# A change to a kernel

A Trainium2 kernel in Tile. Each change is traced through the code before it is run; then its result is given, and at the end why.

## The inputs

From the reference program:

~~~python
D_MODEL = 1024
BATCH = 1
SEQ = 256
DEPTH = 2
CHUNK = 64
Q_BLOCK = 128
N_GROUPS = 4
GROUP_WIDTH = D_MODEL // N_GROUPS
D_MIX = N_GROUPS * GROUP_WIDTH
HEAD_DIM = 64
N_HEADS_G = GROUP_WIDTH // HEAD_DIM
DIFF_D = HEAD_DIM // 2
Q_LORA = 256
KV_LORA = 128
QK_NOPE = 64
QK_ROPE = 32
V_HEAD = HEAD_DIM
ROPE_THETA = 10000.0
IDX_HEADS = 8
IDX_DIM = 32
TOPK_MAX = 256
BAND_CHUNKS = 8
REL_CLIP = 128
D_FF = 2816
N_EXPERTS = 8
TOP_K = 2
D_FF_EXPERT = 3584
N_DENSE = (DEPTH + 1) // 2
N_MOE = DEPTH // 2
EPS = 1e-6
IN_LAYOUT = (
    ('a_q', N_HEADS_G * 2 * DIFF_D), ('a_k', N_HEADS_G * 2 * DIFF_D), ('a_v', N_HEADS_G * 2 * DIFF_D),
    ('b_qd', Q_LORA), ('b_kvd', KV_LORA), ('b_kr', QK_ROPE),
    ('c_q', GROUP_WIDTH), ('c_k', GROUP_WIDTH), ('c_v', GROUP_WIDTH),
    ('c_qi', IDX_HEADS * IDX_DIM), ('c_ki', IDX_DIM), ('c_wi', IDX_HEADS),
    ('d_q', GROUP_WIDTH), ('d_k', GROUP_WIDTH), ('d_v', GROUP_WIDTH),
)
_drawn_inputs = setup_inputs
def setup_inputs(seed: int = 0) -> dict:
    key = jax.random.key(seed)
    ks = jax.random.split(key, 24)
    h = N_HEADS_G
    def nrm(k, shape, fan_in, s=1.0):
        return jax.random.normal(k, shape, jnp.float32) * (s * fan_in ** -0.5)
    def gain(k, shape):
        return 1.0 + 0.1 * jax.random.normal(k, shape, jnp.float32)
    return {
        'x': jax.random.normal(ks[0], (BATCH, SEQ, D_MODEL), jnp.float32),
        'c': jax.random.normal(ks[1], (BATCH, D_MODEL), jnp.float32),
        'ada_w': nrm(ks[2], (DEPTH, D_MODEL, 6 * D_MODEL), D_MODEL, 0.5),
        'ada_b': 0.02 * jax.random.normal(ks[3], (DEPTH, 6 * D_MODEL), jnp.float32),
        'mix_norm_g': gain(ks[4], (DEPTH, D_MODEL)),
        'ffn_norm_g': gain(ks[5], (DEPTH, D_MODEL)),
        'w_in': nrm(ks[6], (DEPTH, D_MODEL, D_IN), D_MODEL),
        'w_out': nrm(ks[7], (DEPTH, D_MIX, D_MODEL), D_MIX),
        'diff_lambda': 0.1 * jax.random.normal(ks[8], (DEPTH, 4, DIFF_D), jnp.float32),
        'diff_norm_g': gain(ks[9], (DEPTH, 2 * DIFF_D)),
        'mla_q_norm_g': gain(ks[10], (DEPTH, Q_LORA)),
        'mla_kv_norm_g': gain(ks[11], (DEPTH, KV_LORA)),
        'mla_w_uq': nrm(ks[12], (DEPTH, Q_LORA, h * (QK_NOPE + QK_ROPE)), Q_LORA),
        'mla_w_ukv': nrm(ks[13], (DEPTH, KV_LORA, h * (QK_NOPE + V_HEAD)), KV_LORA),
        'band_rel_bias': 0.2 * jax.random.normal(ks[14], (DEPTH, h, 2 * REL_CLIP + 1), jnp.float32),
        'ffn_w1': nrm(ks[15], (N_DENSE, D_MODEL, D_FF), D_MODEL),
        'ffn_w3': nrm(ks[16], (N_DENSE, D_MODEL, D_FF), D_MODEL),
        'ffn_w2': nrm(ks[17], (N_DENSE, D_FF, D_MODEL), D_FF),
        'moe_router': nrm(ks[18], (N_MOE, D_MODEL, N_EXPERTS), D_MODEL),
        'moe_w1': nrm(ks[19], (N_MOE, N_EXPERTS, D_MODEL, D_FF_EXPERT), D_MODEL),
        'moe_w3': nrm(ks[20], (N_MOE, N_EXPERTS, D_MODEL, D_FF_EXPERT), D_MODEL),
        'moe_w2': nrm(ks[21], (N_MOE, N_EXPERTS, D_FF_EXPERT, D_MODEL), D_FF_EXPERT),
        'final_norm_g': gain(ks[22], (D_MODEL,)),
    }
def setup_inputs(seed=0):
    import zlib
    import numpy as np
    out = dict(_drawn_inputs(seed))
    spreads = {}
    factors = {'diff_lambda': 3.77, 'mla_q_norm_g': 8.0, 'mla_kv_norm_g': 3.902, 'band_rel_bias': 3.832}
    for name, (base, spread) in spreads.items():
        noise = np.random.default_rng([zlib.crc32(name.encode()), seed]).standard_normal(out[name].shape)
        drawn = base * np.exp(spread * noise) if base else spread * noise
        out[name] = __import__('jax').numpy.asarray(drawn.astype(out[name].dtype))
    for name, factor in factors.items():
        out[name] = (out[name] * factor).astype(out[name].dtype)
    return out
~~~

## The kernel

This version passes the check below. Parts that the changes do not touch are left out, as marked.

~~~python
import math
from contextlib import ExitStack, nullcontext
import numpy as np
import concourse.bass as bass
import concourse.tile as tile
from concourse import mybir
from concourse._compat import with_exitstack
F32 = mybir.dt.float32
F32R = mybir.dt.float32r
BF = mybir.dt.bfloat16
I32 = mybir.dt.int32
U32 = mybir.dt.uint32
# ... lines 13 to 16 left out
P = 128
T = 256
D = 1024
KC = 8
# ... lines 21 to 30 left out
def trunk(ctx, tc, I, out):
    nc = tc.nc
    pe, act, dve, pool = nc.tensor, nc.scalar, nc.vector, nc.gpsimd
    const = ctx.enter_context(tc.tile_pool(name="const", bufs=1))
    ring = ctx.enter_context(tc.tile_pool(name="ring", bufs=NRAW))
    half = ctx.enter_context(tc.tile_pool(name="half", bufs=NHALF))
    main = ctx.enter_context(tc.tile_pool(name="main", bufs=1))
    ps = ctx.enter_context(tc.tile_pool(name="ps", bufs=1, space=PSUM))
    def bank(tag):
        return ps.tile([P, 512], F32, name=tag, tag=tag, bufs={"pj": 4, "sc": 2, "tp": 2}[tag])
    act.preload_act_table_set("natural_log_exp_and_others")
    def load(src, a, b):
        raw = ring.tile([P, 2048], F32, name="raw")
        v = raw[:, :a * b].rearrange("p (a b) -> p a b", a=a)
        nc.sync.dma_start(v, src)
        return v
    def after(inst):
        return tc.issue_after(inst.ins) if inst is not None else nullcontext()
    class Split:
        def __init__(self, v, a, b, late=(None, None)):
            self.per = max(1, 1024 // b)
            self.parts = []
            for k in range(0, a, self.per):
                n = min(self.per, a - k)
                hi = half.tile([P, 1024], F32R, name="hi")[:, :n * b].rearrange("p (a b) -> p a b", a=n)
                lo = half.tile([P, 1024], F32R, name="lo")[:, :n * b].rearrange("p (a b) -> p a b", a=n)
                with after(late[1]):
                    act.copy(hi, v[:, k:k + n])
                with after(late[0]):
                    dve.tensor_sub(lo, v[:, k:k + n], hi.bitcast(F32))
                self.parts.append((hi, lo))
# ... lines 62 to 64 left out
    def load_split(src, a, b, late=(None, None)):
        return Split(load(src, a, b), a, b, late)
    def rows(w, r0, nk, c0, c1):
        return w[r0:r0 + nk * P, c0:c1].rearrange("(k p) n -> p k n", p=P)
    class Acc:
        def __init__(self, tag):
            self.t = bank(tag)
            self.first = True
        def mm(self, o, lhsT, rhs, stop=False):
            pe.matmul(o, lhsT, rhs, start=self.first, stop=stop, skip_group_check=True)
            self.first = False
        def mm3(self, o, s, m, stop=False):
            self.mm(o, s[0], m[0])
            self.mm(o, s[0], m[1])
            self.mm(o, s[1], m[0], stop)
    def put_split(hi, lo, src):
        act.copy(hi, src)
        dve.tensor_sub(lo, src, hi.bitcast(F32))
    sm = const.tile([P, N_S], F32)
    nc.sync.dma_start(sm, I["small"])
    ident = const.tile([P, P], F32)
    nc.sync.dma_start(ident, I["ident"])
    x_raw = load(I["x"].rearrange("b (t p) d -> p (b t) d", p=P), 2, D)
    cz = main.tile([P, KC, T], F32, name="oTl")[:, :, :64]
# ... lines 89 to 99 left out
    dve.memset(mean, 1.0 / D)
# ... lines 101 to 105 left out
    dve.tensor_copy(ident_b, ident)
# ... lines 107 to 110 left out
    class Ada:
# ... lines 112 to 118 left out
        def add(self, m, z, w, stop):
            first = self.acc is None
            if first:
                self.acc = bank(self.tag)[:, :P]
# ... lines 123 to 126 left out
        def finish(self):
            l, c = self.l, self.chunks
            e = main.tile([P, 512], F32, name="rs")[:, :P]
            act.copy(e, self.acc)
            t = bank(self.tag)[:, :P]
            pe.transpose(t, e, ident)
# ... lines 133 to 141 left out
    class Beside:
# ... lines 143 to 146 left out
        def step(self):
            l, m, kh = self.todo.pop(0)
            w = load(rows(I["ada_w"][l], kh * 512, 4, m * 512, m * 512 + 512), 4, 512)
            if kh == 0:
                if len(self.sums) == 2:
                    self.flush()
                self.sum = main.tile([P, 512], F32, name="ada", bufs=2)
# ... lines 154 to 158 left out
            if kh == 1:
                self.sums.append((l, m, self.sum))
        def flush(self):
            l, m, v = self.sums.pop(0)
            b = bank(self.tag)
# ... lines 164 to 166 left out
            act.copy(v[:, :P], b[:, :P])
            pe.transpose(b[:, P:2 * P], v[:, :P], ident)
            a = S_AB + 48 * l + 4 * m
            dve.tensor_add(mods[l][:, m], b[:, P:2 * P:32], sm[:, a:a + 4])
        def upto(self, l, m):
            while self.todo and self.todo[0][:2] < (l, m):
                self.step()
            while self.sums and self.sums[0][:2] < (l, m):
                self.flush()
    beside = Beside([(0, m) for m in range(4, 12)] + [(1, m) for m in range(12)])
    def fill(n=1):
        for _ in range(n):
            if beside.todo:
                beside.step()
    def mod(l, i):
        return mods[l].rearrange("p m j -> p (m j)")[:, 8 * i:8 * i + 8]
    xT = main.tile([P, KC, T], F32, name="xT")
    for t in range(2):
        for g in range(2):
            b = bank("tp").rearrange("p (k f) -> p k f", k=4)
            for k in range(4):
                pe.transpose(b[:, k], x_raw[:, t, (4 * g + k) * P:(4 * g + k + 1) * P], ident)
            dve.tensor_copy(xT[:, 4 * g:4 * g + 4, t * P:(t + 1) * P], b)
    def rsqrt(o, ms, n, f=1.0):
        u = main.tile([P, 2 * T], F32, name="rs")
        y, w = u[:, :n], u[:, T:T + n]
        act.activation(w, ms, AF.Ln, bias=epst, scale=f)
        act.activation(y, w, AF.Exp, scale=-0.5)
        dve.scalar_tensor_tensor(w, ms, EPS / f, y, op0=ALU.add, op1=ALU.mult)
        dve.scalar_tensor_tensor(w, w, -0.5 * f, y, op0=ALU.mult, op1=ALU.mult)
        dve.scalar_tensor_tensor(o, w, 1.5, y, op0=ALU.add, op1=ALU.mult)
    class Stats:
# ... lines 199 to 205 stand in the diff
                self.ms.mm(self.ms.t[:, t:t + 1], sq[:, t * P:t * P + P], mean, self.n == self.nk)
        def tokens(self):
            o = main.tile([P, 2], F32, name="rtok", bufs=2)
            rsqrt(o, self.ms.t[:, :2], 2, 8.0 / self.nk)
            return o
        def rstd(self, o=None, tag=None):
            o = self.tokens() if o is None else o
            b = bank(tag or self.tag)[:, :T]
            for t in range(2):
                pe.matmul(b[:, t * P:t * P + P], o[:, t:t + 1].to_broadcast([P, P]), ident, start=True, stop=True)
# ... lines 216 to 222 stand in the diff
        A = main.tile([P, 8], F32, name="modA", bufs=2)
        gain(A, l, gcol, isc, 0, 8)
        return A
    def gain(A, l, gcol, isc, a, b):
        return dve.scalar_tensor_tensor(A[:, a:b], mod(l, isc)[:, a:b], 1.0, sm[:, gcol + a:gcol + b], op0=ALU.add,
                                        op1=ALU.mult)
    def modulate(l, gcol, ish, isc, ts, hi, lo, edge, by_parts=False):
        A, B = main.tile([P, 8], F32, name="modA", bufs=2), mod(l, ish)
        for k, t in enumerate(ts):
            if k % 4 == 0:
# ... lines 233 to 239 stand in the diff
            if k == EDGE and not by_parts:
                edge[:] = b, a
    def halves():
        return (main.tile([P, KC, T], F32R, name=n) for n in ("hnh", "hnl"))
    st = Stats(KC)
    for k in range(KC):
        st.add(xT[:, k])
    xn = main.tile([P, KC, T], F32, name="oTh")
    xn = list(scaled(st.rstd(), xn))
    def run(steps):
        for _ in steps:
            pass
    def ada(chunks):
        a = Ada(0, chunks, "sc")
        while a.todo:
            a.step()
    C = {}
    def constants_in(wk):
        cst = load(I["cst"].rearrange("p (a n) -> p a n", a=1), 1, N_C)[:, 0]
        alibi = wk.tile([P, 4, T], BF, name="alibi")
        dve.tensor_copy(alibi.rearrange("p h s -> p (h s)"), cst[:, C_ALIBI:C_ALIBI + 1024])
        mask = wk.tile([P, T], F32, name="mask")
        dve.tensor_copy(mask, cst[:, C_MASK:C_MASK + T])
        rope = wk.tile([P, T], F32, name="rope")
        dve.tensor_copy(rope, cst[:, C_ROPE:C_ROPE + T])
        tri_b = const.tile([P, P], BF)
        dve.tensor_copy(tri_b, cst[:, C_TRI:C_TRI + P])
# ... lines 267 to 271 left out
    def mixer(l, wk, ts):
# ... lines 273 to 283 left out
        def project(c0, c1, per, jobs, late=()):
            a = 0
            while a < KC:
# ... lines 287 to 289 left out
                for acc, o, kind, col in jobs:
                    for k in range(n):
                        last = a + k == KC - 1
                        if kind == "fm":
                            acc.mm3(o, w(k, col, col + P), hx(a + k), last)
                        else:
                            t = int(kind[2:])
                            acc.mm3(o, hx(a + k, t * P, t * P + P), w(k, col, col + 256), last)
# ... lines 298 to 303 left out
        def v_out(name, acc):
            v = wk.tile([P, 2, 256], F32, name=name)
            act.copy(v, half2(acc))
            return v
        oTh = main.tile([P, KC, T], F32R, name="oTh")
        oTl = main.tile([P, KC, T], F32R, name="oTl")
        def attend(g, qk, ncomp, bias, v, rowed=False, extra=None, coef=None, post=None):
            for qt in range(2):
# ... lines 312 to 319 left out
                for banks in turns:
                    accs = []
                    for js in banks:
                        acc = Acc("sc")
                        s = acc.t[:, :len(js) * n].rearrange("p (j n) -> p j n", n=n)
                        if extra is not None:
                            extra(acc, s, qt, js, off, n)
                        accs.append((acc, s))
# ... lines 328 to 330 left out
                    for (acc, s), js in zip(accs, banks):
                        w = len(js)
                        nm = wk.tile([P, 4], F32, name="nm", bufs=4)[:, :w]
                        pr = wk.tile([P, 512], F32, name="pr", bufs=4)[:, :w * n].rearrange("p (j n) -> p j n", n=n)
                        for i, j in enumerate(js):
                            dve.tensor_tensor_reduce(pr[:, i], s[:, i], bias(qt, j, off, n), scale=-1.0, scalar=-LOWEST,
                                                     op0=ALU.add, op1=ALU.min, accum_out=nm[:, i:i + 1])
                        for i, j in enumerate(js):
                            act.activation(pr[:, i], pr[:, i], AF.Exp, scale=-1.0, bias=nm[:, i:i + 1],
                                           accum_out=sums[:, j:j + 1])
                            probs[j] = pr[:, i]
                rs = wk.tile([P, 8], F32, name="rsum", bufs=2)
                dve.reciprocal(rs[:, :ncomp], sums[:, :ncomp])
                if coef is not None:
                    dve.tensor_scalar_mul(rs[:, 1:8:2], rs[:, 1:8:2], coef)
                    for h in range(4):
                        dve.tensor_scalar_mul(probs[2 * h], probs[2 * h], rs[:, 2 * h:2 * h + 1])
                        dve.scalar_tensor_tensor(probs[2 * h], probs[2 * h + 1], rs[:, 2 * h + 1:2 * h + 2],
                                                 probs[2 * h], op0=ALU.mult, op1=ALU.add)
                    probs = probs[0::2]
                else:
                    for h in range(4):
                        if g == 1:
                            pool.tensor_scalar(probs[h], probs[h], rs[:, h:h + 1], 0.0, op0=ALU.mult, op1=ALU.add)
                        else:
                            dve.tensor_scalar_mul(probs[h], probs[h], rs[:, h:h + 1])
                pts = []
                for sb in range(qt + 1):
                    b = bank("tp").rearrange("p (h n) -> p h n", h=4)
                    for h in range(4):
                        pe.transpose(b[:, h], probs[h][:, sb * P:sb * P + P], ident)
                    pt = wk.tile([P, 4, P], F32, name="pt", bufs=2)
                    act.copy(pt, b)
                    pts.append(pt)
                ob = bank("tp")[:, :256].rearrange("p (c n) -> p c n", c=2)
# ... lines 366 to 372 left out
                if post is not None:
                    ob = post(ob)
                put_split(*(x[:, 2 * g:2 * g + 2, qt * P:qt * P + P] for x in (oTh, oTl)), ob)
        def qk64(q, k):
            def f(acc, o, qt, h, n):
                r = 64 * (h % 2)
                acc.mm(o, q[r:r + 64, h // 2, qt * P:qt * P + P], k[r:r + 64, h // 2, :n], True)
            return f
        def pair(c0, names, scale=1.0):
# ... lines 382 to 386 left out
            if names[0] is None:
# ... lines 388 to 391 left out
        def mixed(c0, name, late=()):
# ... lines 393 to 403 left out
        steps_c, steps_b = mixed(1696, "cv", (4,)), mixed(512, "va", (0, 4) if l == 0 else ())
# ... lines 405 to 411 left out
        started.append(True)
# ... lines 413 to 432 left out
        raw = ring.tile([P, 2048], F32, name="raw")[:, :KC * 72].rearrange("p (k n) -> p k n", k=KC)
        nc.sync.dma_start(raw[:, :, :40], rows(w_in, 0, KC, 2208, 2248))
        nc.sync.dma_start(raw[:, :, 40:], rows(w_in, 0, KC, 1152, 1184))
        for k0 in range(0, KC, 4):
            w2_ = []
            for n in ("hi", "lo"):
                w2_.append(half.tile([P, 1024], F32R, name=n)[:, :512].rearrange("p (k n) -> p k n", k=4))
            hi, lo = w2_
            for (o0, o1), (s0, s1) in (((0, 64), (0, 64)), ((64, 96), (40, 72)), ((96, 112), (56, 72)),
                                       ((112, 128), (40, 56))):
                put_split(hi[:, :, o0:o1], lo[:, :, o0:o1], raw[:, k0:k0 + 4, s0:s1])
            for k in range(4):
                sk.mm3(sk.t[:, :T], (hi[:, k], lo[:, k]), hx(k0 + k), k0 + k == KC - 1)
        ki = wk.tile([P, T], F32, name="ki")
        for r in range(4):
            act.copy(ki[32 * r:32 * r + 32], sk.t[:32, :T])
# ... lines 449 to 453 left out
        b = bank("tp")[:, :128].rearrange("p (t n) -> p t n", t=2)
        for t in range(2):
            pe.transpose(b[:, t], kw[:, t * P:t * P + P], ident[:64, :64])
        dve.tensor_copy(wi, b[:, :, 32:40])
        sel = []
        def indexer():
            for qt in range(2):
# ... lines 461 to 464 left out
                for h0 in range(0, 8, per):
                    s = bank("sc").rearrange("p (j n) -> p j n", j=per)
# ... lines 467 to 480 left out
                sel.append(sl)
        def group_c():
            cq, ck = pair(1184, ("cq", "ck"), 0.125)
            def slopes(acc, s, qt, js, off, n):
                acc.mm(s, ident_b, alibi[:, js.start:4:js.step, off:off + n])
            return lambda: attend(2, qk64(cq, ck), 4, lambda qt, j, off, n: sel[qt], cv, rowed=True, extra=slopes)
        def group_d():
            rel = [wk.tile([P, 2, T], F32, name="rel", tag=n) for n in ("qnh", "qnl")]
            for i in range(2):
                nc.sync.dma_start(rel[i], I["rel"][l][:, 2 * i:2 * i + 2])
            dq, dk = pair(2248, ("dq", "dk"), 0.125)
            adv = Acc("pj")
            run(project(2760, 3016, 8, [(adv, half2(adv)[:, 0], "tm0", 0), (adv, half2(adv)[:, 1], "tm1", 0)]))
            vd = v_out("vd", adv)
            return lambda: attend(3, qk64(dq, dk), 4, lambda qt, j, off, n: rel[j // 2][:, j % 2, off:off + n], vd, rowed=True)
        def group_b():
            run(steps_b)
            va, aqd = got["va"]
            qd = wk.tile([P, 2, T], F32, name="qd")
            act.copy(qd, half2(aqd))
            ab = Acc("pj")
            run(project(1024, 1152, 8, [(ab, half2(ab)[:, 0], "fm", 0)]))
            kvd = wk.tile([P, 1, T], F32, name="kvd")
            act.copy(kvd, half2(ab)[:, 0:1])
            qnh = wk.tile([P, 2, T], F32R, name="qnh")
            qnl = wk.tile([P, 2, T], F32R, name="qnl")
            kvh = wk.tile([P, 1, T], F32R, name="kvh")
            kvl = wk.tile([P, 1, T], F32R, name="kvl")
            qg = wk.tile([P, 2], F32, name="qg")
            dve.tensor_scalar_mul(qg, sm[:, S_QG + 2 * l:S_QG + 2 * l + 2], 96.0 ** -0.5)
            for src, nk, gain, dh, dl in ((qd, 2, qg, qnh, qnl), (kvd, 1, sm[:, S_KG + l:S_KG + l + 1], kvh, kvl)):
                st = Stats(nk)
                for k in range(nk):
# ... lines 514 to 520 stand in the diff
        def group_b2(qnh, qnl, kvh, kvl):
            wq_raw = load(I["mla_w_uq"][l].rearrange("(k p) n -> p k n", p=P), 2, 384)
            uqh = half.tile([P, 1024], F32R, name="hi").rearrange("p (k h n) -> p k h n", k=2, h=4)
            uql = half.tile([P, 1024], F32R, name="lo").rearrange("p (k h n) -> p k h n", k=2, h=4)
            for k in range(2):
                w4 = wq_raw[:, k].rearrange("p (h n) -> p h n", h=4)
                for (o0, o1), (s0, s1) in (((0, 96), (0, 96)), ((96, 112), (80, 96)), ((112, 128), (64, 80))):
                    put_split(uqh[:, k, :, o0:o1], uql[:, k, :, o0:o1], w4[:, :, s0:s1])
            ukv = load_split(I["mla_w_ukv"][l].rearrange("(k p) n -> p k n", p=P), 1, 512)
            qb = wk.tile([96, 4, T], F32, name="qb")
            kb = wk.tile([96, 4, T], F32, name="kb")
            def turn(dst, src, nh):
                t1, t2 = (wk.tile([P, 512], F32, name="rl", bufs=2).rearrange("p (h n) -> p h n", h=2) for _ in range(2))
                dve.tensor_mul(t1[64:96, :nh], src[64:96], rope[64:96, None, :].to_broadcast([32, nh, T]))
                dve.tensor_mul(t2[64:96, :nh], src[96:128], rope[96:128, None, :].to_broadcast([32, nh, T]))
                dve.tensor_add(dst, t1[64:96, :nh], t2[64:96, :nh])
            kr = wk.tile([P, T], F32, name="kr")[:, None, :]
            turn(kr[64:96], krs[:, None, :], 1)
            act.copy(kb[64:96], kr[64:96].to_broadcast([32, 4, T]))
            for h0 in range(0, 4, 2):
                a = Acc("pj")
                for h in range(2):
                    for k in range(2):
                        a.mm3(half2(a)[:, h], (uqh[:, k, h0 + h], uql[:, k, h0 + h]), (qnh[:, k], qnl[:, k]), k == 1)
                act.copy(qb[:64, h0:h0 + 2], half2(a)[:64])
                turn(qb[64:96, h0:h0 + 2], half2(a), 2)
            for h0 in range(0, 4, 2):
                a = Acc("pj")
                for h in range(2):
                    a.mm3(half2(a)[:, h], ukv(0, (h0 + h) * P, (h0 + h) * P + P), (kvh[:, 0], kvl[:, 0]), True)
                act.copy(kb[:64, h0:h0 + 2], half2(a)[:64])
            a = Acc("pj")
            uv = tuple(u.rearrange("p (h n) -> p h n", h=4)[:, :, 64:] for u in ukv(0, 0, 512))
            for t in range(2):
                a.mm3(half2(a)[:, t].rearrange("p (h n) -> p h n", h=4),
                      (kvh[:, 0, t * P:t * P + P], kvl[:, 0, t * P:t * P + P]), uv, True)
            vb = v_out("vb", a)
            def qk_b(acc, o, qt, h, n):
                acc.mm(o, qb[:, h, qt * P:qt * P + P], kb[:, h, :n], True)
            return lambda: attend(1, qk_b, 4, masked, vb)
        def group_a(va):
            aq, aks = pair(0, (None, "aks"))
            spread(aq, 32.0 ** -0.5)
            def qk_a(acc, o, qt, j, n):
                acc.mm(o, mq[:, j, qt * P:qt * P + P], aks[:, j // 4, :n], True)
            def post_a(ob):
                o2 = wk.tile([P, 512], F32, name="rl", bufs=2)
                sq, r = o2[:, :256], o2[:, 256:]
                act.activation(sq, ob.rearrange("p c n -> p (c n)"), AF.Square)
                ms = bank("tp")[:, :256]
                pe.matmul(ms, blocks, sq, start=True, stop=True)
# ... lines 572 to 594 left out
        return oTh, oTl
    def add_gated(ys, gate, tag):
        st = Stats(KC, tag)
        for k in range(KC):
            dve.scalar_tensor_tensor(xT[:, k], ys[k], gate[:, k:k + 1], xT[:, k], op0=ALU.mult, op1=ALU.add)
            st.add(xT[:, k])
            yield st, k
    def normed(steps):
        for st, _ in steps:
            pass
        return scaled(st.rstd())
    def mix_out(l, oTh, oTl):
        accs = [Acc("pj") for _ in range(4)]
        ys = [accs[k // 2].t[:, (k % 2) * T:(k % 2) * T + T] for k in range(KC)]
        order = [1, 0, 3, 2]
        for i, g in enumerate(order):
            w = load_split(rows(I["w_out"][l], g * 256, 2, 0, D), 2, D)
            for k in range(2):
                for d in range(KC):
                    accs[d // 2].mm3(ys[d], w(k, d * P, d * P + P), (oTh[:, 2 * g + k], oTl[:, 2 * g + k]),
                                     i == 3 and k == 1)
        return add_gated(ys, mod(l, 2), "tp")
    def dense(l, wk, ts):
        (hh, hl), edge = halves(), []
        run(modulate(l, S_FG + 8 * l, 3, 4, ts, hh, hl, edge))
        accs = [Acc(t) for t in ("sc", "sc", "tp", "tp")]
# ... lines 621 to 624 left out
        def hidden(s):
# ... lines 626 to 630 left out
            for f in range(2):
                acc = Acc("pj")
                for i, w in enumerate((a, b)):
                    for k in range(KC):
                        acc.mm3(acc.t[:, i * T:i * T + T], w(k, f * P, f * P + P), (hh[:, k], hl[:, k]), k == KC - 1)
                u = wk.tile([P, 512], F32, name="pr", bufs=4)
                s1, gg = u[:, :T], u[:, T:]
                last = act.activation(s1, acc.t[:, :T], AF.Silu)
# ... lines 639 to 641 left out
                dve.tensor_mul(gg, acc.t[:, T:], s1)
                put_split(gh[:, f], gl[:, f], gg)
                gs[s].append((gh[:, f], gl[:, f]))
        def down(s):
            c = load_split(rows(w2, s * 256, 2, 0, D), 2, D)
            for f in range(2):
                for d in range(KC):
                    accs[d // 2].mm3(ys[d], c(f, d * P, d * P + P), gs[s][f], s == nst - 1 and f == 1)
# ... lines 650 to 656 left out
        return add_gated(ys, mod(l, 5), "pj")
    with tc.tile_pool(name="wk", bufs=1) as wk:
# ... lines 659 to 662 left out
        ts = normed(mix_out(0, *o))
# ... lines 664 to 668 left out
def moe(tc, I, out, L):
    nc = tc.nc
    pe, act, dve, pool = nc.tensor, nc.scalar, nc.vector, nc.gpsimd
    (ring, main, bank, Acc, load, Split, rows, put_split, beside, after, gains, mod, mix_out, o, xT, ident, epst, sm) = (
        L[n] for n in "ring main bank Acc load Split rows put_split beside after gains mod mix_out o xT ident epst sm".split())
# ... lines 674 to 676 left out
    queue, loaded, turns = [], [], [0]
    def wants(kind, e, c):
        w = I["moe_" + kind][0, e]
        for i in range(2):
            if kind == "w2":
                queue.append((rows(w, c * 512 + i * 256, 2, 0, D), 2, D))
            else:
                queue.append((rows(w, i * 512, 4, c * 512, c * 512 + 512), 4, 512))
    wants("w1", 0, 0)
    wants("w3", 0, 0)
    for i, (e, c) in enumerate(steps):
        if i + 1 < len(steps):
            wants("w1", *steps[i + 1])
            wants("w3", *steps[i + 1])
        wants("w2", e, c)
    def ahead(n):
        while len(loaded) < n and queue:
            src, a, b = queue.pop(0)
            if turns[0] % (NRAW + MORE) in BESIDE:
                v = mk.tile([P, 2048], F32, name="more", bufs=MORE).rearrange("p (a b) -> p a b", a=a)
                nc.sync.dma_start(v, src)
            else:
                v = load(src, a, b)
            turns[0] += 1
            loaded.append((v, a, b))
    def take(late=(None, None)):
        ahead(1)
        return Split(*loaded.pop(0), late)
# ... lines 705 to 725 stand in the diff
            r = k % 4
# ... lines 727 to 733 stand in the diff
            pe.transpose(lt[:, t].rearrange("p q m -> p (q m)"), lge[:, t * P:t * P + P], ident)
        lo_ = mk.tile([P, 2, NE], F32, name="lo_")
        for t in range(2):
            dve.tensor_reduce(lo_[:, t], lt[:, t].rearrange("p q m -> p m q")[:, :NE], AX.X, ALU.add)
        rtok = st.tokens()
        rstd = st.rstd(rtok, "pj")
        acc = mk.tile([P, 2, D], F32, name="acc")
        for t in range(2):
            for g in range(2):
                b = bank("sc").rearrange("p (k f) -> p k f", k=4)
                for k in range(4):
                    pe.transpose(b[:, k], xT[:, 4 * g + k, t * P:(t + 1) * P], ident)
                act.copy(acc[:, t, g * 512:g * 512 + 512], b.rearrange("p k f -> p (k f)"))
        for t in range(2):
            dve.scalar_tensor_tensor(lo_[:, t], lo_[:, t], rtok[:, t:t + 1], lbs, op0=ALU.mult, op1=ALU.add)
        m8 = mk.tile([P, 2, 8], F32, name="m8")
        ix = mk.tile([P, 2, 8], U32, name="ix")
        ixf = mk.tile([P, 2, 8], F32, name="ixf")
        for t in range(2):
            dve.max(m8[:, t], lo_[:, t])
            dve.max_index(ix[:, t], m8[:, t], lo_[:, t])
        dve.tensor_copy(ixf, ix)
        oh = mk.tile([P, 2, 2, NE], F32, name="oh")
        for t in range(2):
            for i in range(2):
                dve.tensor_scalar(oh[:, t, i], iota[:, :NE], ixf[:, t, i:i + 1], None, op0=ALU.is_equal)
        S = mk.tile([P, 2, NE], F32, name="S")
        dve.tensor_add(S, oh[:, :, 0], oh[:, :, 1])
        Sb = mk.tile([P, 2, NE], BF, name="Sb")
        dve.tensor_copy(Sb, S)
        pp = Acc("tp")
        pv = pp.t[:, :24].rearrange("p (t e) -> p t e", t=3)
        pp.mm(pv[:, 0], tri_b, Sb[:, 0], True)
        pp.mm(pv[:, 1], ones_b, Sb[:, 0])
        pp.mm(pv[:, 1], tri_b, Sb[:, 1], True)
        pp.mm(pv[:, 2], ones_b, Sb[:, 0])
        pp.mm(pv[:, 2], ones_b, Sb[:, 1], True)
        pos = mk.tile([P, 3, NE], F32, name="pos")
        dve.tensor_copy(pos, pv)
        most = mk.tile([P, 1], F32, name="most")
        dve.tensor_reduce(most, pos[:, 2], AX.X, ALU.max)
        most_i = mk.tile([P, 1], I32, name="most_i")
        dve.tensor_copy(most_i, most)
        hth = main.tile([P, 2, D], F32R, name="hnh")
        htl = main.tile([P, 2, D], F32R, name="hnl")
        for g in range(2):
            bs = [bank("pj").rearrange("p (k f) -> p k f", k=4) for _ in range(2)]
            for k in range(4):
                u = y[:, 4 * g + k]
                dve.tensor_mul(u, u, rstd)
                act.activation(u, u, AF.Identity, bias=B[:, 4 * g + k:4 * g + k + 1])
                for t in range(2):
                    pe.transpose(bs[t][:, k], u[:, t * P:(t + 1) * P], ident)
            for t in range(2):
                put_split(hth[:, t, g * 512:g * 512 + 512], htl[:, t, g * 512:g * 512 + 512],
# ... lines 789 to 804 stand in the diff
                v = a.t.rearrange("p (i e s) -> p i e s", i=2, e=2)
# ... lines 806 to 840 stand in the diff
                pe.transpose(b[:, j], g[:, j * P:j * P + P], ident)
            gh = mk.tile([P, 4, P], F32R, name="mgh", bufs=2)
            gl = mk.tile([P, 4, P], F32R, name="mgl", bufs=2)
            put_split(gh, gl, b)
            return gh, gl
        def down(e, c, gh, gl):
            if c == 0:
                OE[e] = [Acc("sc"), Acc("sc")]
            oe = OE[e]
            for jh in range(2):
                ww = take()
                for j in range(2):
                    jj = jh * 2 + j
                    for n in range(2):
# ... lines 855 to 893 stand in the diff
                hs = []
                for w in (I["moe_w1"][0, e], I["moe_w3"][0, e]):
                    a = Acc("pj")
                    for kh in range(2):
                        ww = spare_load(rows(w, kh * 512, 4, c * 512, c * 512 + 512), 4, 512)
# ... lines 899 to 905 stand in the diff
                for j in range(4):
                    pe.transpose(b[:, j], s1[:, j * P:j * P + P], ident)
                gT = mk.tile([P, 4, P], F32, name="mgh", bufs=2)
                act.copy(gT, b)
                for jh in range(2):
                    ww = spare_load(rows(I["moe_w2"][0, e], c * 512 + jh * 256, 2, 0, D), 2, D)
                    for j in range(2):
                        for n in range(2):
                            oe[n].mm(oe[n].t, gT[:, jh * 2 + j], ww[:, j, n * 512:n * 512 + 512],
# ... lines 915 to 921 stand in the diff
                    d = acc[:, t, n * 512:n * 512 + 512]
                    dve.scalar_tensor_tensor(d, a.t, G[:, t, e:e + 1], d, op0=ALU.mult, op1=ALU.add)
        done = gather(0)
        with after(done[3][0]):
            gt = mk.tile([P, 2, 2], F32, name="gt")
            dve.tensor_sub(gt[:, :, 1], m8[:, :, 1], m8[:, :, 0])
            act.activation(gt[:, :, 1], gt[:, :, 1], AF.Exp)
            dve.tensor_scalar_add(gt[:, :, 0], gt[:, :, 1], 1.0)
            dve.reciprocal(gt[:, :, 0], gt[:, :, 0])
            dve.tensor_mul(gt[:, :, 1], gt[:, :, 1], gt[:, :, 0])
            G = mk.tile([P, 2, NE], F32, name="G")
            for t in range(2):
                dve.tensor_scalar(G[:, t], oh[:, t, 0], gt[:, t, 0:1], None, op0=ALU.mult)
                dve.scalar_tensor_tensor(G[:, t], oh[:, t, 1], gt[:, t, 1:2], G[:, t], op0=ALU.mult, op1=ALU.add)
        h1 = up(0, 0, ((None, None), done[EARLY[0]]))
# ... lines 937 to 942 stand in the diff
                h1 = up(*steps[i + 1])
            gT = turn(g)
            if i + 1 < len(steps):
                g = gated(*steps[i + 1], h1, up(*steps[i + 1]))
            down(e, c, *gT)
            if c == NC - 1:
                back(e)
            if (e, c) == (3, NC - 1):
                ahead(5)
                many = nc.values_load(most_i[0:1, 0:1], min_val=0, max_val=T)
                with tc.If(many > P):
                    for x in range(NE):
                        beyond(x)
        fg = ring.tile([P, 2048], F32, name="raw")[:, :D]
        fgi = I["final_norm_g"]
        nc.sync.dma_start(fg, bass.AP(tensor=fgi.tensor, offset=fgi.offset, ap=[[0, P], [1, D]]))
        for t in range(2):
            fo = ring.tile([P, 2048], F32, name="raw")
            sq, o = fo[:, :D], fo[:, D:]
            fs = mk.tile([P, 4], F32, name="fs", bufs=2)
            ss, v, y, z = (fs[:, i:i + 1] for i in range(4))
            act.activation(sq, acc[:, t], AF.Square, accum_out=ss)
            dve.tensor_scalar(v, ss, 1.0 / D, EPS, op0=ALU.mult, op1=ALU.add)
            act.activation(y, v, AF.Ln)
            act.activation(y, y, AF.Exp, scale=-0.5)
            dve.tensor_mul(z, v, y)
            dve.tensor_mul(z, z, y)
            dve.tensor_scalar(z, z, -0.5, 1.5, op0=ALU.mult, op1=ALU.add)
            dve.tensor_mul(z, z, y)
            for n in range(0, D, 512):
                dve.scalar_tensor_tensor(o[:, n:n + 512], acc[:, t, n:n + 512], z, fg[:, n:n + 512], op0=ALU.mult,
                                         op1=ALU.mult)
                nc.sync.dma_start(out[0, t * P:t * P + P, n:n + 512], o[:, n:n + 512])
EDGE = 2
# ... lines 977 to 984 stand in the diff
    return (np.arange(P)[:, None] < 64) & (np.arange(T)[None, :] >= 192)
def constants():
    cst = np.zeros((P, N_C), np.float32)
    i = np.arange(P)
    cst[:, C_TRI:C_TRI + P] = i[:, None] < i[None, :]
    cst[:, C_IOTA:C_IOTA + P] = i[None, :]
    s = np.arange(T)
    dist = np.abs(i[:, None] + P - s[None, :]).astype(np.float32)
    for h in range(4):
        cst[:, C_ALIBI + h * T:C_ALIBI + h * T + T] = np.where(hidden(), NEG, -(2.0 ** (-2.0 * (h + 1))) * dist)
    cst[:, C_MASK:C_MASK + T] = np.where(hidden(), NEG, 0.0)
    inv = np.float32(10000.0) ** (-np.arange(0, 32, 2, dtype=np.float32) / np.float32(32))
    ang = (s.astype(np.float32)[:, None] * inv[None, :].astype(np.float32)).T
    cos, sin = np.cos(ang), np.sin(ang)
    cst[64:80, C_ROPE:C_ROPE + T] = cos
    cst[80:96, C_ROPE:C_ROPE + T] = cos
    cst[96:112, C_ROPE:C_ROPE + T] = -sin
    cst[112:128, C_ROPE:C_ROPE + T] = sin
    return cst
def kernel(**inputs):
    import concourse.bacc as _bacc
    from concourse.bass_utils import run_bass_kernel_spmd as _run
    a = {n: np.ascontiguousarray(v) for n, v in inputs.items()}
    def cols(v):
        return v.reshape(-1, P).T
    rb = a["band_rel_bias"]
    offset = np.clip(np.arange(P)[:, None] + P - np.arange(T)[None, :], -128, 128) + 128
    arrays = {
# ... lines 1013 to 1015 left out
        "ident": np.eye(P, dtype=np.float32),
# ... lines 1017 to 1027 left out
    out = nc.dram_tensor("out_0_dram", (1, T, D), F32, kind="ExternalOutput").ap()
# ... lines 1029 to 1032 left out
~~~

## The check

Each version is built for the chip and then run in the instruction-level simulator with its race detector on. The run must end, and the outputs must be finite and agree with the reference within bounds. A version can fail by a data race, a semaphore race, a deadlock, NaN or inf, wrong values, a read of memory that it has not written, or a refusal by the build. The simulator fills memory that was never written with NaN and refuses most reads of bytes that still belong to an earlier tile. Tile gives a tile its slot at its first write; tiles of one tag take their slots in the order in which the code first writes them, while other ready work may be reordered; a deadlock over slots is found when the kernel is built. The race detector takes semaphore waits and drains, with what follows from them, as order. Queue order serves between TensorE's matmuls and transposes, except in the row-tile case below; on another engine it does not order a compute instruction's write after an earlier compute instruction's read, whatever the distance. It also counts as data races, when nothing orders them, two engines on one PSUM bank and 32-partition quadrant, reads included; two matmuls from different row tiles of one tiling mode into one bank and quadrant; and two Pool instructions in which different Q7 cores both read or both write the same 16 partitions, the cores being counted from each operand's start partition. A wait on an engine's compute instruction covers its earlier compute instructions. Most reads of SBUF or PSUM bytes last written under another tensor's name are refused, padding included.

## Change 1, to the kernel above

~~~diff
--- before.py
+++ after.py
@@ -199,7 +199,9 @@
         def __init__(self, nk, tag="tp"):
             self.nk, self.n, self.tag, self.ms = nk, 0, tag, Acc(tag)
         def add(self, x):
-            sq = main.tile([P, T], F32, name="sq", bufs=4)
+            if self.n % 2 == 0:
+                self.sq = main.tile([P, 2 * T], F32, name="sq", bufs=2)
+            sq = self.sq[:, self.n % 2 * T:][:, :T]
             act.activation(sq, x, AF.Square)
             self.n += 1
             for t in range(2):
@@ -216,7 +218,7 @@
             return b
     def scaled(rstd, dst=None):
         for k in range(KC):
-            t = main.tile([P, T], F32, name="hn_t", bufs=2) if dst is None else dst[:, k]
+            t = main.tile([P, T], F32, name="hn", bufs=4) if dst is None else dst[:, k]
             dve.tensor_mul(t, xT[:, k], rstd)
             yield t
     def gains(l, gcol, isc):
@@ -233,7 +235,7 @@
                 if k:
                     yield
                 edge[:] = gain(A, l, gcol, isc, k, k + 4), None
-            u = main.tile([P, T], F32, name="hn_u", bufs=2)
+            u = main.tile([P, T], F32, name="hn", bufs=4)
             act.activation(hi[:, k], t, AF.Identity, scale=A[:, k:k + 1], bias=B[:, k:k + 1])
             a = act.activation(u, t, AF.Identity, scale=A[:, k:k + 1], bias=B[:, k:k + 1])
             b = dve.tensor_sub(lo[:, k], u, hi[:, k].bitcast(F32))
@@ -514,7 +516,7 @@
                     st.add(src[:, k])
                 rstd = st.rstd()
                 for k in range(nk):
-                    u = main.tile([P, T], F32, name="hn_u", bufs=2)
+                    u = main.tile([P, T], F32, name="hn", bufs=4)
                     dve.scalar_tensor_tensor(u, src[:, k], gain[:, k:k + 1], rstd, op0=ALU.mult, op1=ALU.mult)
                     put_split(dh[:, k], dl[:, k], u)
             return va, lambda: group_b2(qnh, qnl, kvh, kvl)
@@ -705,21 +707,15 @@
     beside.upto(1, 12)
     with ExitStack() as stack:
         mk = stack.enter_context(tc.tile_pool(name="mk", bufs=1))
-        rt = main.tile([P, KC * 32], F32, name="hn_u", bufs=2).rearrange("p (k n) -> p k n", k=KC)
+        rt = main.tile([P, KC * 32], F32, name="hn", bufs=4).rearrange("p (k n) -> p k n", k=KC)
         nc.sync.dma_start(rt, I["router"])
         A, B = gains(1, S_FG + 8, 4), mod(1, 3)
-        gfr = mk.tile([P, D], F32, name="gfr")
-        for g in range(2):
-            b = bank("sc").rearrange("p (k f) -> p k f", k=4)
-            for k in range(4):
-                pe.transpose(b[:, k], mod(1, 5)[:, 4 * g + k:4 * g + k + 1].to_broadcast([P, P]), ident)
-            act.copy(gfr[:, g * 512:g * 512 + 512], b.rearrange("p k f -> p (k f)"))
         lb = bank("sc")[:, :NE]
         for k in range(KC):
             pe.matmul(lb, B[:, k:k + 1].to_broadcast([P, P]), rt[:, k, :NE], start=(k == 0), stop=(k == KC - 1))
         lbs = mk.tile([P, NE], F32, name="lbs")
         dve.tensor_copy(lbs, lb)
-        y = mk.tile([P, KC * T], F32, name="xl").rearrange("p (k t) -> p k t", k=KC)
+        y = main.tile([P, KC, T], F32, name="oTl")
         lg = bank("tp")[:, :T]
         for st, k in mix_out(1, *o):
             pool.tensor_scalar(y[:, k], xT[:, k], A[:, k:k + 1], 0.0, op0=ALU.mult, op1=ALU.add)
@@ -727,7 +723,7 @@
             pe.matmul(lg[32 * r:32 * r + 32], rt[:, k], y[:, k], start=(k < 4), stop=(k >= 4), skip_group_check=True,
                       tile_position=(0, 32 * r))
         ahead(NRAW + MORE)
-        lge = main.tile([P, T], F32, name="hn_u", bufs=2)
+        lge = main.tile([P, T], F32, name="hn", bufs=4)
         act.copy(lge, lg)
         lt = bank("tp")[:, :T].rearrange("p (t q m) -> p t q m", t=2, q=4)
         for t in range(2):
@@ -789,16 +785,12 @@
                           bs[t].rearrange("p k f -> p (k f)"))
         XG = {}
         def gather(pr):
-            hot = mk.tile([P, 2, 2, P], F32R, name="hot", bufs=2)
+            hot = main.tile([P, 2, 2, P], F32R, name="rs")
             for e in range(2):
                 for t in range(2):
                     dve.tensor_scalar(hot[:, t, e], iota, pos[:, t, 2 * pr + e:2 * pr + e + 1],
                                       S[:, t, 2 * pr + e:2 * pr + e + 1], op0=ALU.is_equal, op1=ALU.mult)
-            if pr % 2 == 0:
-                xs = [main.tile([P, KC, T], F32R, name=n) for n in ("oTh", "oTl")]
-            else:
-                xs = [main.tile([P, KC, T], F32R, name="xT"), mk.tile([P, KC * T], F32R, name="xl").rearrange("p (k t) -> p k t", k=KC)]
-            xh, xl = (x.rearrange("p k (e s) -> p k e s", e=2) for x in xs)
+            xs = [main.tile([P, 2, KC, P], F32R, name=("oTh", "oTl", "xT")[(2 * pr + e) % 3]) for e in range(2)]
             done = []
             for k in range(KC):
                 a = Acc("tp")
@@ -806,35 +798,35 @@
                 for i, src in enumerate((hth, htl)):
                     for t in range(2):
                         a.mm(v[:, i], src[:, t, k * P:k * P + P], hot[:, t], t == 1)
-                a = act.copy(xh[:, k], v[:, 0])
-                done.append((dve.tensor_copy(xl[:, k], v[:, 1]), a))
+                a = act.copy(xs[0][:, :, k], v[:, :, 0])
+                done.append((dve.tensor_copy(xs[1][:, :, k], v[:, :, 1]), a))
             st = mk.tile([P, 2, T], F32, name="st", bufs=2)
             for e in range(2):
                 b = bank("tp")[:, :T]
                 for t in range(2):
                     pe.transpose(b[:, t * P:t * P + P], hot[:, t, e].bitcast(F32), ident)
                 dve.tensor_copy(st[:, e], b)
-            XG[pr] = xh, xl, st
+            for e in range(2):
+                XG[2 * pr + e] = xs[e], st[:, e]
             return done
-        OE = {}
+        OE, gfr = {}, []
         def up(e, c, late=((None, None), (None, None))):
-            xh, xl, _ = XG[e // 2]
+            x = XG[e][0]
             a = Acc("pj")
             for kh in range(2):
                 ww = take(late[kh])
                 for k in range(4):
                     kk = kh * 4 + k
-                    a.mm3(a.t, (xh[:, kk, e % 2], xl[:, kk, e % 2]), ww(k, 0, 512), kk == KC - 1)
+                    a.mm3(a.t, (x[:, 0, kk], x[:, 1, kk]), ww(k, 0, 512), kk == KC - 1)
             return a.t
         def gated(e, c, h1, h3):
-            s1 = mk.tile([P, 512], F32, name="ms1", bufs=2)
+            s1 = main.tile([P, 512], F32, name="sq", bufs=2)
             last = act.activation(s1, h1, AF.Silu)
             if (e, c) == steps[-1]:
                 with tc.issue_after(last.ins):
                     act.preload_act_table_set("natural_log_exp_and_others")
-            g = mk.tile([P, 512], F32, name="mg", bufs=2)
-            dve.tensor_mul(g, h3, s1)
-            return g
+            dve.tensor_mul(s1, h3, s1)
+            return s1
         def turn(g):
             b = bank("tp").rearrange("p (j s) -> p j s", j=4)
             for j in range(4):
@@ -855,39 +847,41 @@
                         oe[n].mm3(oe[n].t, (gh[:, jj], gl[:, jj]), ww(j, n * 512, n * 512 + 512),
                                   c == NC - 1 and jj == 3)
         def back(e):
-            st = XG[e // 2][2]
+            st = XG[e][1]
             os = []
             for n in range(2):
                 o = main.tile([P, 512], F32, name="ada", bufs=2)
-                dve.tensor_mul(o, OE[e][n].t, gfr[:, n * 512:n * 512 + 512])
+                for i in range(0, 512, T):
+                    dve.tensor_mul(o[:, i:i + T], OE[e][n].t[:, i:i + T], gfr[(n * 512 + i) // T])
                 os.append(o)
             for t in range(2):
                 for n in range(2):
                     b = bank("tp")
-                    pe.matmul(b, st[:, e % 2, t * P:t * P + P], os[n], start=True, stop=True)
+                    pe.matmul(b, st[:, t * P:t * P + P], os[n], start=True, stop=True)
                     d = acc[:, t, n * 512:n * 512 + 512]
                     dve.scalar_tensor_tensor(d, b, G[:, t, e:e + 1], d, op0=ALU.mult, op1=ALU.add)
         def spare_load(src, a, b):
-            v = main.tile([P, KC, T], F32, name="xT").rearrange("p k t -> p (k t)").rearrange("p (a b) -> p a b", a=a)
+            v = main.tile([P, KC, T], F32, name="oTh").rearrange("p k t -> p (k t)").rearrange("p (a b) -> p a b", a=a)
             nc.sync.dma_start(v, src)
             return v
         def beyond(e):
-            hot = main.tile([P, T], F32R, name="hn_u", bufs=2).rearrange("p (t s) -> p t s", t=2)
+            raw = ring.tile([P, 2048], F32, name="raw")
+            x = raw[:, :1024].rearrange("p (k s) -> p k s", k=KC)
+            hot = raw[:, 1024:1280].rearrange("p (t s) -> p t s", t=2)
+            st = raw[:, 1280:1536]
             for t in range(2):
                 at = mk.tile([P, 1], F32, name="bat", bufs=2)
                 dve.tensor_scalar_add(at, pos[:, t, e:e + 1], -float(P))
                 dve.tensor_scalar(hot[:, t], iota, at, S[:, t, e:e + 1], op0=ALU.is_equal, op1=ALU.mult)
-            st = main.tile([P, T], F32, name="hn_u", bufs=2)
             b = bank("tp")[:, :T]
             for t in range(2):
-                pe.transpose(b[:, t * P:t * P + P], hot[:, t].bitcast(F32), ident)
+                pe.transpose(b[:, t * P:t * P + P], hot[:, t], ident)
             dve.tensor_copy(st, b)
-            x = mk.tile([P, KC * T], F32, name="xl").rearrange("p (k t) -> p k t", k=KC)[:, :, :P]
             for k in range(KC):
                 a = Acc("tp")
                 for i, src in enumerate((hth, htl)):
                     for t in range(2):
-                        a.mm(a.t[:, :P], src[:, t, k * P:k * P + P], hot[:, t], i == 1 and t == 1)
+                        a.mm(a.t[:, :P], src[:, t, k * P:k * P + P].bitcast(F32), hot[:, t], i == 1 and t == 1)
                 dve.tensor_copy(x[:, k], a.t[:, :P])
             oe = [Acc("sc"), Acc("sc")]
             for c in range(NC):
@@ -899,7 +893,7 @@
                         for k in range(4):
                             a.mm(a.t, x[:, kh * 4 + k], ww[:, k], kh == 1 and k == 3)
                     hs.append(a.t)
-                s1 = mk.tile([P, 512], F32, name="ms1", bufs=2)
+                s1 = main.tile([P, 512], F32, name="sq", bufs=2)
                 act.activation(s1, hs[0], AF.Silu)
                 dve.tensor_mul(s1, hs[1], s1)
                 b = bank("tp").rearrange("p (j s) -> p j s", j=4)
@@ -915,7 +909,8 @@
                                      c == NC - 1 and jh == 1 and j == 1)
             for n in range(2):
                 o = main.tile([P, 512], F32, name="ada", bufs=2)
-                dve.tensor_mul(o, oe[n].t, gfr[:, n * 512:n * 512 + 512])
+                for i in range(0, 512, T):
+                    dve.tensor_mul(o[:, i:i + T], oe[n].t[:, i:i + T], gfr[(n * 512 + i) // T])
                 for t in range(2):
                     a = Acc("tp")
                     a.mm(a.t, st[:, t * P:t * P + P], o, True)
@@ -937,6 +932,14 @@
         h3 = up(0, 0, (done[EARLY[1]], done[EARLY[2]]))
         g = gated(0, 0, h1, h3)
         for i, (e, c) in enumerate(steps):
+            if i == 2:
+                for q in range(4):
+                    b = bank("tp")[:, :T]
+                    for k in range(2):
+                        pe.transpose(b[:, k * P:k * P + P], mod(1, 5)[:, 2 * q + k:2 * q + k + 1].to_broadcast([P, P]),
+                                     ident)
+                    gfr.append(main.tile([P, T], F32, name="hn", bufs=4))
+                    act.copy(gfr[q], b)
             if e % 2 == 1 and c == 3 and e + 1 < NE:
                 gather(e // 2 + 1)
             if i + 1 < len(steps):
@@ -977,8 +980,8 @@
 XF = (0,1,0,0,0,0), (0,0,0,0,0,0)
 FILLS = 1, 1
 EARLY = 1, 3, 5
-MORE = 3
-BESIDE = (6, 7, 8)
+MORE = 6
+BESIDE = (6, 7, 8, 9, 10, 11)
 NRAW = 6
 NHALF = 4
 def hidden():
~~~

### Trace

1. Hunks in order.
- `Stats.add`: tag `sq` goes from 4 slots of 1 KiB to 2 slots of 2 KiB; one tile serves two adds.
- `scaled`, `modulate`, `group_b`: `hn_t` and `hn_u` (2 slots each) merge into `hn` (4 slots of 1 KiB).
- `moe` head: `rt` moves to `hn`; the early `gfr` block (two `sc` banks) goes; `y` moves from `xl` in `mk` to `oTl` in `main` (1 slot).
- `lge` moves to `hn`.
- `gather`: `hot` moves to `rs` (1 slot); `xs` holds one tile per expert, rotating over `oTh`, `oTl`, `xT`.
- `gather` copies: `act` reads `v[:, :, 0]`, `dve` reads `v[:, :, 1]` of one `tp` bank; `XG` is indexed by expert; `up` follows; `gated` works in place on an `sq` tile.
- `back`: reads `gfr` as four `hn` tiles; `spare_load` moves to `oTh`; `beyond` carves `x`, `hot`, `st` from one `raw` tile, fp32.
- `beyond`: `s1` on `sq`; `gfr` read in pieces.
- Step loop: `gfr` is built at `i == 2` through `tp` banks.
- `MORE` 3 to 6, `BESIDE` 6..11.

2. `sq` in `Stats`. With nk = 8, adds 0,1 share tile 0, adds 6,7 share tile 3. With nk = 1, n = 0 allocates a tile and writes columns 0:256; the matmuls read `sq[:, t * P:t * P + P]` of that half only. Each `Stats` starts at n = 0 and allocates before use.

3. `hn` in `modulate`. For each k the lazy `scaled` writes `t_k`, then `u_k` is written from `t_k`. The write order is t0, u0, t1, u1, t2. `t2` needs t0 released, and t0's readers are the two activations of k = 0. `u7` needs a slot freed by an earlier trip, whose readers precede it. At most two tiles are needed at once, so four slots give no cycle. In `moe`, `rt` and `lge` take two of four.

4. `y` on tag `oTl`, one slot. `o` is the pair returned by `mixer`, tiles `oTh` and `oTl`. Question: does `y` need the slot while the old `oTl` still has readers behind it? The line is `for st, k in mix_out(1, *o):`. `mix_out` has no `yield`; it issues all `mm3` reads of `oTl[:, 2 * g + k]` and then returns `add_gated`. The first write of `y` is `pool.tensor_scalar(y[:, k], xT[:, k], ...)` in the loop body, after `xT[:, k]` is updated from `ys[k]`. The `mix_out` matmuls need only weights, `half` slots and `pj` banks, none of them held by `y`. The old tile is released and `y` takes the slot. All eight `y[:, k]` are written before `u = y[:, 4 * g + k]` reads them.

5. `gather(0)`. Names: e = 0 gives index 0, `oTh`; e = 1 gives index 1, `oTl`. Each tile is 2 × 8 × 128 × 4 B = 8 KiB, the slot size. `oTl` needs `y` released. The last readers of `y` are the transposes that build `hth`/`htl`, which the gather matmuls depend on anyway. `hot` is 2 × 2 × 128 × 4 B = 2 KiB, equal to the `rs` tile `[P, 2 * T]`. The previous `rs` user is `rsqrt` inside `st.tokens()`, finished before `rstd`. No printed line uses `rs` between gathers.

6. Index check. `v` is `p i e s`, with i the hi/lo half. `v[:, :, 0]` is `[p, i, s]` for expert 0 and lands in `xs[0][:, :, k]`, shape `[p, 2, P]`. `up` reads `x[:, 0, kk]` and `x[:, 1, kk]`, hi then lo. Both copies write F32R destinations from an fp32 PSUM source on the same two engines as before, one PSUM input each. The Trainium skill, PSUM — Partial Sum Buffer, states that two engines on one bank and quadrant collide, reads included. Both copies read one tile, and Tile serialises same-bank pairs of engines within a tensor.

7. Rotation over three slots. Experts 0..7 map to `oTh`, `oTl`, `xT`, `oTh`, `oTl`, `xT`, `oTh`, `oTl`. `gather(1)` is issued at e = 1, c = 3. It writes expert 2 into `xT` and expert 3 into `oTh`. Expert 0's last `up` was issued during step (0, NC−2), so `oTh` is free; expert 1 is live in `oTl`, untouched. `xT` was last read by the `acc` transposes. `gather(2)` at (3,3): expert 4 into `oTl` (expert 1 done), expert 5 into `xT` (expert 2 done), expert 3 live in `oTh`. `gather(3)` at (5,3): expert 6 into `oTh`, expert 7 into `oTl`, expert 5 live in `xT`. No write waits on a later reader.

8. The `If` at (3, NC−1), NC = 3584/512 = 7. In that trip both `up(4, 0)` calls precede it. Live tiles: expert 4 in `oTl`, expert 5 in `xT`. `oTh` held expert 3, whose last `up` was issued at (3,5). `spare_load` on `oTh` therefore finds the slot free, and `a * b` = 2048 fills it.

9. Ring slots at the `If`. Question: does `ahead(5)` leave a `raw` slot for `beyond`? The cycle is 12 turns, 0..5 on `raw`, 6..11 on `more`. At most five tiles are outstanding, since `take` only tops up to 1 after the initial 12 have drained. Count: 4 takes before the loop, then 6 per trip; trip i = 27 ends at 4 + 28 × 6 = 172 takes. 172 mod 12 = 4, so the five prefetched are turns 4, 5, 6, 7, 8: two `raw` tiles. Four slots remain for the eight successive `beyond` tiles. At the start, `ahead(12)` takes six `raw` and six `more`, matching both counts; no printed line takes a `raw` tile before the first `take`.

10. `beyond` reads. `hot` (1024:1280) is written for both t, `st` (1280:1536) whole, `x` (0:1024) for all k, each before its read. The matmul now has both operands as fp32 through `bitcast(F32)`, as `hi.bitcast(F32)` is read elsewhere; `hth` remains the same tensor. With 512 assignments over 8 experts the mean is 64, so the branch may not run.

11. `sq` in the step loop, 2 slots. `g_i` is read by `turn(g)` before `gated` writes `g_{i+1}`. Across the `If`, g for (4,0) stays live in one slot, and `beyond`'s `s1` tiles use the other one at a time: each is released after its four transposes. `dve.tensor_mul(s1, h3, s1)` is an exact in-place overlap with one PSUM input.

12. `gfr`. Tile q holds features 256q..256q+255, from `mod(1, 5)` columns 2q and 2q+1. `back` uses index `(n * 512 + i) // T`: 0, 1, 2, 3 for features 0, 256, 512, 768. The first `back` is at i = 6, after i = 2. Four tiles fill `hn`; `rt` and `lge` are finished, and `beyond` no longer allocates on the tag. The `tp` bank is filled by two non-accumulating transposes and fully read by `act.copy`. No `tp` tile is held across trips, because `turn` empties its bank into `gh`, `gl`. The Copy sits between Silu activations; the Trainium skill, ScalarE: Activation LUTs, states copy is in every table set. The removed block only ordered its own `sc` banks.

13. Space per partition. `main`: `sq` stays 4 KiB, `hn` 4 KiB replaces 2 + 2. `mk` loses `gfr` 4, `xl` 8, `hot` 4, `ms1` 4, `mg` 4 = 24 KiB and gains 3 × 8 = 24 KiB of `more`. The net is 0 bytes.

14. Weighing. No fault was found. The riskiest new access is `y` taking the single `oTl` slot, closed by `mix_out` issuing all its `mm3` reads before `return add_gated(...)`. Next are the slots needed inside the `If`, covered by steps 8, 9 and 11. The forecast is a pass.

Verdict before the run: it passes the check (chance of passing: 80 in 100).

### Result

The version deadlocked.

~~~text
DeadlockException: Deadlock detected!
Tile more_14987 (needed by I-14988, InstDMACopy from kernel.py::699) is waiting for a slot of tag 'more' (without tag= or offset=, a tile's tag is its name) of pool 'mk' (bufs=6); all of that tag's slots are held by more_11307, more_11309, more_11311, more_14764, more_14787, more_14809.
Tile hi_14699 (needed by I-14701, InstTensorCopy from kernel.py::58) is waiting for a slot of tag 'hi' (without tag= or offset=, a tile's tag is its name) of pool 'half' (bufs=4); all of that tag's slots are held by hi_14649, hi_14653, hi_14669, hi_14673.
Tile sq_11415 (needed by I-11327, BassTileConditionalBlock from kernel.py::956) is waiting for a slot of tag 'sq' (without tag= or offset=, a tile's tag is its name) of pool 'main' (bufs=2); only 1 of that tag's slots is held (by sq_11238), but this control-flow block can't start until as many are free as its body uses.
If the tiles on a line above must be live at the same time, raise bufs= for their tag or give some of them another tag.
  line 1032, in kernel: with tile.TileContext(nc, schedule_with_timeline_sim=True) as tc:
~~~

## Trying a fix

The third line names the fault: the conditional block I-11327 needs as many free `sq` slots as its body uses, and sq_11238 holds one of two. Before `with tc.If(many > P):`, `gated(4, 0, ...)` leaves its result in `sq`. Its reader, `turn(g)`, is issued in the next trip and takes a `tp` bank, a tag the body also uses. The change moved the `s1` tiles of `beyond` from `ms1` to `sq`, so block and `turn(g)` wait for each other. Step 11 counted one `s1` at a time. The `more` and `hi` lines likely show later work piled up behind this. The repair can give `s1` a tag with nothing live across the `If`: `ada` fits in size, and `back(3)` is its last earlier user. No other printed tag in the body holds a tile read only behind the block's banks.

~~~diff
--- before.py
+++ after.py
@@ -894,5 +894,5 @@
                             a.mm(a.t, x[:, kh * 4 + k], ww[:, k], kh == 1 and k == 3)
                     hs.append(a.t)
-                s1 = main.tile([P, 512], F32, name="sq", bufs=2)
+                s1 = main.tile([P, 512], F32, name="ada", bufs=2)
                 act.activation(s1, hs[0], AF.Silu)
                 dve.tensor_mul(s1, hs[1], s1)
~~~

The body no longer asks for `sq`, so the live `g` cannot hold up the block. Its `ada` slots are freed by the matmuls of `back(3)`, issued earlier, and inside the body `s1` and `o` follow one another, each read before the second-next write. Space stays the same. The remaining risk is `raw`: two prefetched tiles must be released by the splits that follow the block before all six slots are free; four `hi` and `lo` slots suffice for those. Chance of passing: 77 in 100.

The patched version passed the check.

The pass confirms that nothing held across the `If` keeps the body from its slots. It does not show whether `many > P` held, and the patched version was not run on a chip. That sq_11238 is `g` for (4,0) is inferred from the printed order; the lines that build `steps` are left out. The patch cures the fault. It gives up `beyond`'s share in the `sq` merge: `s1` and `o` now rotate over the two `ada` slots.

## Why change 1 failed

The rule comes from the message: for a tag like `sq`, whose tiles in the body are all new there, a `tc.If` block starts only when as many of its slots are free as its body uses, so slots are counted at the block's entry, not tile by tile.

In the passing kernel, `beyond` and `gated` shared `ms1`, but the tile live across the `If` was on `mg`, which the body never used. Both `ms1` slots were therefore free at entry. `return s1` took that protection away, because the activation's own tile became the one carried into the next trip.

On a chip. The build stops while the instructions are being ordered, so no program exists and nothing reaches a chip.

The trace in hindsight. Step 11 stood on the fault and closed it: "g for (4,0) stays live in one slot, and `beyond`'s `s1` tiles use the other one at a time". It assumed that slots inside `tc.If` are handed out tile by tile, as in straight-line code. It never asked what the block needs at entry.

Step 9's count is right: 172 takes, then turns 4 to 8, so two `raw` and three `more` tiles. Its close, "Four slots remain for the eight successive `beyond` tiles", rests on the same assumption, yet `raw` caused no deadlock in the patched version. The likely reason is that the two prefetched tiles are released by splits that need no tag of the body. Step 14 inherited the error by calling the `If` covered.

To carry over. When a change merges or moves tags used inside a `tc.If` body, list for each tag the tiles live across the block, and ask whether their last readers can run before it. For a tag whose tiles in the body are all new there, check that the slots free at entry cover the body's use, which may be all `bufs` when the body allocates the tag repeatedly.
